# A change to a kernel

A Trainium2 kernel in raw Bass. Each change is traced through the code before it is run; then its result is given, and at the end why.

## The inputs

From the reference program:

~~~python
D_MODEL = 1024
BATCH = 1
SEQ = 512
DEPTH = 2
A_HEADS = 16
A_KV_HEADS = 4
A_HEAD_DIM = 64
A_REP = A_HEADS // A_KV_HEADS
IDX_HEADS = 8
IDX_DIM = 64
IDX_TOPK_MAX = 256
Q_BLOCK = 128
A_Q = A_HEADS * A_HEAD_DIM
A_KV = A_KV_HEADS * A_HEAD_DIM
A_IN = A_Q + 2 * A_KV + IDX_HEADS * IDX_DIM + IDX_DIM + IDX_HEADS
A_SPLITS = (A_Q, A_Q + A_KV, A_Q + 2 * A_KV, A_Q + 2 * A_KV + IDX_HEADS * IDX_DIM,
            A_Q + 2 * A_KV + IDX_HEADS * IDX_DIM + IDX_DIM)
B_HEADS = 4
B_DK = D_MODEL // 2 // B_HEADS
B_DV = D_MODEL // B_HEADS
B_GATE_RANK = 16
B_GATE_TAU = 16.0
B_CHUNK = 64
B_QK = B_HEADS * B_DK
B_V = B_HEADS * B_DV
B_IN = 2 * B_QK + 2 * B_V + B_GATE_RANK
B_SPLITS = (B_QK, 2 * B_QK, 2 * B_QK + B_V, 2 * B_QK + 2 * B_V)
D_FF = 4 * D_MODEL
ROPE_THETA = 500000.0
ROT_DIM = A_HEAD_DIM // 4
LN_EPS = 1e-5
RMS_EPS = 1e-6
DN_ALPHA = (2 * DEPTH) ** 0.25
DN_BETA = (8 * DEPTH) ** -0.25
N_A_LAYERS = (DEPTH + 1) // 2
N_B_LAYERS = DEPTH // 2
DEPTH_2 = 1
def setup_inputs(seed=0):
    out = dict(first_inputs(seed))
    for name, value in second_inputs(seed + 1).items():
        if name != "x":
            out[name + "_2"] = value
    return out
def setup_inputs(seed=0):
    import zlib
    import numpy as np
    out = dict(_drawn_inputs(seed))
    spreads = {}
    factors = {'b_b_a': 5.668,
     'b_g_norm': 8.0,
     'norm_mix_g_2': 8.0,
     'q_norm_g_2': 8.0,
     'k_norm_g_2': 8.0,
     'conv_b_2': 200.0,
     'mlstm_norm_g_2': 31.79,
     'norm_ffn_g_2': 11.503,
     'final_norm_g_2': 22.954}
    for name, (base, spread) in spreads.items():
        noise = np.random.default_rng([zlib.crc32(name.encode()), seed]).standard_normal(out[name].shape)
        drawn = base * np.exp(spread * noise) if base else spread * noise
        out[name] = jnp.asarray(drawn.astype(out[name].dtype))
    for name, factor in factors.items():
        out[name] = (out[name] * factor).astype(out[name].dtype)
    return out
~~~

## The kernel

This version passes the check below. Parts that the changes do not touch are left out, as marked.

~~~python
from contextlib import ExitStack
import numpy as np
import concourse.bass as bass
from concourse import mybir
F = mybir.dt.float32
R = mybir.dt.float32r
I32 = mybir.dt.int32
U8 = mybir.dt.uint8
ALU = mybir.AluOpType
ACT = mybir.ActivationFunctionType
AX = mybir.AxisListType.X
P = 128
T = 4
SEQ = 512
# ... lines 15 to 23 left out
C_ID, C_CB, C_CBT, C_ONE, C_INV, C_RC, C_RS = 0, 128, 256, 384, 512, 520, 776
C_END = 1032
def constants():
# ... lines 27 to 33 left out
    inv = np.float32(10000.0) ** (-np.arange(0, 32, 2, dtype=np.float32) / np.float32(32))
# ... lines 35 to 48 left out
        self.sem, self.n, self.value = sem, 0, {}
    def up(self, *names):
        self.n += 1
        for name in names:
            self.value[name] = self.n
        return self.sem, 1
    def at(self, name):
        return self.sem, self.value.get(name, 0)
# ... lines 57 to 63 left out
    def wait_ge(self, sem, value):
        if value > self.seen.get(sem.name, 0):
            self.seen[sem.name] = value
            self.engine.wait_ge(sem, value)
class Count:
    def wait_ge(self, sem, value):
        return self
    def then_inc(self, sem, by):
        return self
# ... lines 73 to 77 left out
class Banks:
    def __init__(self):
        self.of, self.read = {}, {}
        self.restart()
    def restart(self):
        self.order, self.user, self.before = list(range(8)), [None] * 8, {}
    def take(self, name, hold=False):
        b = self.order.pop(0)
        if not hold:
            self.order.append(b)
        self.before[name], self.user[b], self.of[name] = self.user[b], name, b
        return b
    def drop(self, name):
        self.order.append(self.of[name])
    def free(self, name, sem):
        return self.read.get(self.before[name], (sem, 0))
# ... lines 94 to 104 left out
    def take(self, prepare, look=1):
        i = self.used
        while i in self.ada_of:
            i += 1
        self.used = i + 1
        self.reach(prepare, look)
        return i
# ... lines 112 to 226 left out
def program(nc, x, positions, a_w_in, a_w_o, b_w_in, b_w_a2, b_b_a, b_g_norm, b_w_o, ln_mix_g, ln_mix_b,
# ... lines 228 to 231 left out
    with ctx:
        def sb(name, shape, dt=F):
            return ctx.enter_context(nc.sbuf_tensor(name, shape, dt))
        def sem(name):
            return ctx.enter_context(nc.semaphore(name))
        h = sb("h", [P, T, D])
        xh = sb("xh", [P, 8, SEQ], R)
        xl = sb("xl", [P, 8, SEQ], R)
# ... lines 240 to 242 left out
        with nc.sbuf_tensor("rz", [P, T, 1024], F) as rz:
            pass
        uh = sb("uh", [P, 2, 4, SEQ], R)
        with nc.sbuf_tensor("pl", [P, 8, SEQ], F) as pl:
            pass
        ul = sb("ul", [P, 2, 4, SEQ], R)
        C = sb("C", [P, C_END])
# ... lines 250 to 259 left out
        rot = sb("rot", [P, 2, T, 16])
        iw = sb("iw", [P, T, 8])
        m8 = sb("m8", [P, 8])
        att = sb("att", [P, 3, 16, T])
# ... lines 264 to 272 left out
        with nc.sbuf_tensor("A", [P, 13344], F) as A:
# ... lines 274 to 279 left out
        bank = [ctx.enter_context(nc.psum_tensor(f"bank{i}", [P, 512], F)) for i in range(8)]
        sums = nc.dram_tensor("sums", (8, 2, T, P), F, kind="Internal").ap()
        s_gemm = Signal(sem("s_gemm"))
        s_turn = Signal(sem("s_turn"))
        s_mm = Signal(sem("s_mm"))
        s_high = Signal(sem("s_high"))
        s_xhigh = Signal(sem("s_xhigh"))
        s_act = Signal(sem("s_act"))
        s_low = Signal(sem("s_low"))
        s_xlow = Signal(sem("s_xlow"))
        s_xhalf = Signal(sem("s_xhalf"))
        s_row = Signal(sem("s_row"))
        s_step = Signal(sem("s_step"))
        s_plow = Signal(sem("s_plow"))
        s_pool = Signal(sem("s_pool"))
        s_raw = [sem(f"s_raw{i}") for i in range(NRAW)]
        s_h = [sem(f"s_h{t}") for t in range(T)]
        s_in = sem("s_in")
        s_ident = sem("s_ident")
        s_first = sem("s_first")
        s_gb = sem("s_gb")
        s_sums = sem("s_sums")
        s_inv = sem("s_inv")
        s_out = sem("s_out")
        signals = [s_gemm, s_turn, s_mm, s_high, s_xhigh, s_act, s_low, s_xlow, s_xhalf, s_row, s_step, s_plow, s_pool]
        G_WA2, G_M2, G_QK, G_FIN = 5, 9, 11, 12
        banks = Banks()
        chunks, slot_of, ada_of, mixed, core2 = weight_plan(a_w_in, a_w_o, b_w_in, b_w_o, mlp_w_up, mlp_w_down, w_ada_2, w_in_2, w_out_2,
                                            w_gate_2, w_up_2, w_down_2)
        slots = [(wh[:, 0], wl[:, 0]), (wh[:, 1], wl[:, 1]), (wh2, wl2), (wh3, wl3), (wal[:, 0], wal[:, 1])]
# ... lines 310 to 321 left out
        ident = C[:, C_ID:C_ID + P]
# ... lines 323 to 340 left out
        small_loads = [(posi[:, :], posn), (A[:, 12288:13312], lmask), (col(0, 80), cols[:, 0:80]), (col(256, 64), cols[:, 80:144]),
                       (GNC, cols[:, 192:200]), (MNC, cols[:, 200:204]), (BADA, cols[:, 144:192]),
                       (GB, gate_b_2[0].partition_broadcast(P))]
# ... lines 344 to 358 left out
        cosd, sind = rot[:, 0, :, :], rot[:, 1, :, :]
        qT = A[:, 0:4096].rearrange("p (j s) -> p j s", j=8)
# ... lines 361 to 365 left out
        tmp = A[:, 9216:11264].rearrange("p (t n) -> p t n", t=T)
# ... lines 367 to 369 left out
        picked = gb[:, 1024:1536]
        rel = [A[:, 11264 + 512 * i:11776 + 512 * i] for i in range(4)]
        def by_pool(i):
# ... lines 373 to 379 stand in the diff
        gk_ = A[:, 2048:4096].rearrange("p (h s) -> p h s", h=4)
        gv = A[:, 4096:8192].rearrange("p (t n) -> p t n", t=T)
        bb = A[:, 8192:10240].rearrange("p (h s) -> p h s", h=4)
# ... lines 383 to 407 left out
        PB2 = [rawf[:, 4096 + 512 * i:4608 + 512 * i] for i in range(3)] + [pl[:, 3]]
# ... lines 409 to 423 left out
        def tensor_program(pe):
# ... lines 425 to 433 left out
            def turn(key, src, nt, ready):
                for j in range(nt):
                    b = banks.take((key, j))
                    w.wait_ge(*banks.free((key, j), s_act.sem))
# ... lines 438 to 440 left out
                    step.then_inc(*s_turn.up((key, j)))
            def gemm_tok(key, n, x_key, ticks=0, last_ticks=None, after=None, before=None, x_ready=None):
# ... lines 443 to 445 left out
                while k0 < 8:
# ... lines 447 to 452 left out
                    for t in range(T):
# ... lines 454 to 457 left out
                        if k0 == 0:
                            w.wait_ge(*banks.free((key, t), s_act.sem))
                        for k in range(nk):
# ... lines 461 to 463 left out
                            w.wait_ge(*s_xlow.at(x_ready(t, kk) if x_ready else (x_key, kk)))
# ... lines 465 to 478 left out
            def gemm_T(key, x_key, ticks=0, at_end=None):
# ... lines 480 to 484 left out
                for j in range(max(1, ncol // P)):
                    o = bank[banks.take((key, j))][0:n, :]
                    w.wait_ge(*banks.free((key, j), s_act.sem))
                    c = slice(j * P, j * P + n)
                    for k in range(8):
                        w.wait_ge(*s_xlow.at((x_key, k)))
# ... lines 491 to 500 left out
            def panel_row(key, hi, lo, k0, ready, nk, first, i, t):
                for c in range(2):
                    H, L = parts(i[c])[0:2]
                    if first:
                        banks.take((key, t, c))
                        w.wait_ge(*banks.free((key, t, c), s_act.sem))
# ... lines 507 to 524 left out
            def turn_row(key, t, src, ready):
                for q in range(4):
                    name = (key, t // 2, q)
                    if t % 2 == 0:
                        banks.take(name, True)
                        w.wait_ge(*banks.free(name, s_act.sem))
# ... lines 531 to 551 left out
            def cross(row_key, hi, lo, k0, k_ready, nk, first, x_key, groups, src, ready):
# ... lines 553 to 565 left out
                for p in range(2):
                    cols = slice(256 * p, 256 * p + 256)
                    for key, i in taken if p == 0 else taken[2:] + taken[:2]:
                        H, L, nk_, ncol = parts(i)
                        n, nj = min(P, ncol), max(1, ncol // P)
                        if p == 0:
                            w.wait_ge(*low_of(i))
                            for j in range(nj):
                                banks.take((key, j), True)
                                w.wait_ge(*banks.free((key, j), s_act.sem))
                        for k in range(8):
                            w.wait_ge(*s_xlow.at((x_key, p, k)))
# ... lines 578 to 590 left out
            def first_half(key, hi, lo, ready, look=1):
# ... lines 592 to 594 left out
                for c in range(2):
# ... lines 596 to 598 left out
                    for t in range(T):
                        o = bank[banks.of[key, t, c]][:, :]
                        w.wait_ge(*banks.free((key, t, c), s_act.sem))
# ... lines 602 to 608 left out
            def first_by_pairs(key, x_key, src, ready):
                i = [cur.take(skip), cur.take(skip, 2)]
                for p in range(2):
                    for c in range(2):
                        H, L, nk, ncol = parts(i[c])
                        w.wait_ge(*low_of(i[c]))
                        for t in (2 * p, 2 * p + 1):
                            b = banks.take((key, t, c), True)
                            w.wait_ge(*banks.free((key, t, c), s_act.sem))
                            for k in range(nk):
                                w.wait_ge(*s_xlow.at((x_key, p, k)))
# ... lines 620 to 627 left out
            def ada_sum():
                while cur.owed:
                    r = cur.owed.pop()
                    b = banks.take(("ada", r))
                    w.wait_ge(*banks.free(("ada", r), s_act.sem))
# ... lines 633 to 637 left out
            def ada_turn():
                while summed:
                    r = summed.pop()
                    b = banks.take(("adaT", r))
                    w.wait_ge(*banks.free(("adaT", r), s_act.sem))
# ... lines 643 to 645 left out
                    step.then_inc(*s_turn.up(("adaT", r)))
            def down(key, n, nf, last=False, look=1):
# ... lines 648 to 650 left out
                else:
                    for c in range(2):
# ... lines 653 to 655 left out
                        w.wait_ge(*s_xlow.at((key, "u", n)))
                        for t in range(T):
                            name = ((key, "down", n), t, c)
                            o = bank[banks.take(name)][:, :]
                            w.wait_ge(*banks.free(name, s_act.sem))
# ... lines 661 to 667 left out
                s_gemm.mark((key, "u read", n))
# ... lines 669 to 674 left out
            def attend(key, bufs, PTs, qv, kv_, vv_, nheads, grp, causal, q_ready):
                N = nheads * T // 2
# ... lines 677 to 679 left out
                def scores(u):
# ... lines 681 to 684 left out
                    for i in (2 * u, 2 * u + 1):
                        w.wait_ge(*banks.free((key, "s", i), s_act.sem))
# ... lines 687 to 693 left out
                def turn_p(i):
                    n = width(i // 2 % T)
                    b = banks.take((key, "p", i))
                    w.wait_ge(*banks.free((key, "p", i), s_act.sem))
                    if key == "A":
                        w.wait_ge(*s_act.at((key, "exp", i)))
                    else:
                        w.wait_ge(*(s_pool if by_pool(i) else s_step).at((key, "norm", i)))
                    for kb in range(n // P):
                        step = pe.transpose(bank[b][:, kb * P:(kb + 1) * P], bufs[i % NB][:, kb * P:(kb + 1) * P], ident)
                    step.then_inc(*s_turn.up((key, "p", i)))
                def outs(j, g):
                    if g == 0:
                        banks.take((key, "o", j), True)
                        w.wait_ge(*banks.free((key, "o", j), s_act.sem))
# ... lines 709 to 715 left out
                        for p in range(2):
                            step = pe.matmul(o[64 * p:64 * p + 64, c], vv_(kb, (2 * j + p) // grp), PTs[p][:, kb, c],
                                             start=kb == 0, stop=kb == last)
# ... lines 719 to 724 stand in the diff
                        scores(u)
                    g = u - lag
# ... lines 727 to 732 stand in the diff
                    yield
            def warm(n):
                b = banks.take(("warm", n))
                w.wait_ge(*banks.free(("warm", n), s_act.sem))
                w.wait_ge(s_ident, 16)
                for _ in range(n):
                    step = pe.transpose(bank[b][:, 0:P], ident, ident)
                step.then_inc(*s_turn.up(("warm", n)))
                banks.read["warm", n] = s_turn.at(("warm", n))
# ... lines 742 to 753 left out
            w.wait_ge(*banks.free("ikT", s_act.sem))
            w.wait_ge(*s_act.at(("ik", 0)))
            for t in range(T):
                step = pe.transpose(bank[b][:, t * 72:(t + 1) * 72], ikf[:, t * P:(t + 1) * P], ident[0:72, 0:72])
            step.then_inc(*s_turn.up("ikT"))
            turn("iqT", tmp, 4, s_step.at("rot iq"))
            turn("ikT2", kd1, 1, s_step.at("rot ik"))
            for t in range(1, T):
                n = P * (t + 1)
                for hh in range(8):
                    half = slice(64 * (hh % 2), 64 * (hh % 2) + 64)
                    b = banks.take(("index", t, hh))
                    w.wait_ge(*banks.free(("index", t, hh), s_act.sem))
# ... lines 767 to 774 left out
            jobs.append(later("kT", kd, s_pool.at("rot k")))
            gemm_tok(("q", 0), 512, "x", 2)
            jobs.append(later(("qT", 0), tmp, s_pool.at("rot q")))
            def a_ready(hd):
                return [s_act.at((("qT", hd // 8), 3)), s_act.at(("kT", 3)), s_act.at(("kv", T - 1))]
            heads = attend("A", PB1, PT1, qT, kT, lambda kb, g: vt[:, kb, g * 64:g * 64 + 64], 16, 4, True, a_ready)
            gemm_tok(("q", 1), 512, "x", 2, after=lambda t: t and next(heads))
            assert not jobs
            for n, _ in enumerate(heads):
                if n == 1:
                    turn(("qT", 1), tmp, 4, s_pool.at("rot q1"))
# ... lines 786 to 793 left out
            for q in range(4):
                b = banks.take(("zz", q))
                w.wait_ge(*banks.free(("zz", q), s_act.sem))
# ... lines 797 to 801 left out
            def levels():
                for i in range(len(UNITS) + 4):
                    if 0 <= i - 3 < len(UNITS):
# ... lines 805 to 807 left out
                        w.wait_ge(*banks.free(("lv", i - 3), s_act.sem))
# ... lines 809 to 819 left out
            def decays(c):
                yield from idle(2)
                b = banks.take(("kdT", c))
                w.wait_ge(*banks.free(("kdT", c), s_act.sem))
# ... lines 824 to 826 left out
                step.then_inc(*s_turn.up(("kdT", c)))
            def chunks_of_gla():
# ... lines 829 to 832 left out
                for c in range(4):
                    QE, KD, AT = wb[c % 2], wb[2 + c % 2], ATs[c]
                    for f in range(2):
                        if c < 3:
                            b = banks.take(("st", c, f), True)
                            w.wait_ge(*banks.free(("st", c, f), s_act.sem))
# ... lines 839 to 845 left out
                        w.wait_ge(*banks.free(("go", c, f), s_act.sem))
# ... lines 847 to 1057 left out
        def scalar_program(act):
# ... lines 1059 to 1061 left out
            def high(i):
# ... lines 1063 to 1065 left out
                if i == 0:
                    w.wait_ge(s_first, 16)
                    act.activation(wh[:, 0, 0:n // 2], raw[:, 0, 0:n // 2], ACT.Copy).then_inc(*s_high.up("first"))
                    w.wait_ge(*landed(i))
                    act.activation(wh[:, 0, n // 2:n], raw[:, 0, n // 2:n], ACT.Copy).then_inc(*s_high.up(i))
# ... lines 1071 to 1074 left out
                if lent.get(i) == "o1":
                    w.wait_ge(*s_mm.at(("A", "o", 7, 1)))
                    if slot_of[i] == 3:
                        w.wait_ge(*s_xlow.at(("A", "o", 7)))
                elif lent.get(i) == "o2":
                    w.wait_ge(*s_turn.at(("y", "row", T - 1)))
                elif lent.get(i) == "o3":
                    w.wait_ge(*s_turn.at(("ymT", 3)))
                act.activation(slots[slot_of[i]][0][:, 0:n], raw[:, i % NRAW, 0:n], ACT.Copy).then_inc(*s_high.up(i))
            def turned_to(key, nt, dst):
                for j in range(nt):
                    w.wait_ge(*s_turn.at((key, j)))
                    act.activation(dst[:, j, :], bank[banks.of[key, j]][:, :], ACT.Copy).then_inc(*s_act.up((key, j)))
# ... lines 1088 to 1129 left out
            def scaled(dst, ps, gain, shift, k, signal, name):
                if shift is None:
                    act.activation(dst, ps, ACT.Copy, scale=gain[:, k:k + 1]).then_inc(*signal.up(name))
                else:
                    act.activation(dst, ps, ACT.Identity, bias=shift[:, k:k + 1], scale=gain[:, k:k + 1]).then_inc(*signal.up(name))
            def half(x_key, p, gain, shift):
                for k in range(8):
                    name, n = ((x_key, p, k // 2), 2) if p < 2 else ((x_key, "alone", p, k // 4), 4)
                    m = SEQ // n
                    w.wait_ge(*s_turn.at(name))
                    ps = bank[banks.of[name]][:, (k % n) * m:(k % n) * m + m]
                    if k > 3:
                        w.wait_ge(*s_xlow.at((x_key, p, k - 4)))
                    elif p:
                        w.wait_ge(*s_xlow.at((x_key, 0 if p < 3 else 2, k + 4)))
# ... lines 1145 to 1147 left out
                    else:
                        scaled(xh[:, k, span(p)], ps, gain, shift, k, s_xhigh, (x_key, p, k))
# ... lines 1150 to 1169 left out
            def copy_to(name, dst, ps, scale=1.0):
                act.activation(dst, ps, ACT.Copy, scale=scale).then_inc(*s_act.up(name))
                banks.read[name] = s_act.at(name)
            def rms_sum(key, t, junk, x_key=None):
                w.wait_ge(*s_row.at((key, "h", t)))
                w.wait_ge(*s_act.now())
                if x_key and t > 1:
                    w.wait_ge(*s_turn.at((x_key, "row", t - 2)))
                act.activation(junk, h[:, t, :], ACT.Square, accum_out=ssq[:, t, 0:1]).then_inc(*s_act.up((key, "sq", t)))
            def rms_row(key, t, dst):
                w.wait_ge(*s_row.at((key, "root", t)))
                w.wait_ge(*s_act.at((key, "sq", t)))
                act.activation(dst(t), h[:, t, :], ACT.Copy, scale=ln_rs[:, t:t + 1]).then_inc(*s_act.up((dst_name[key], t)))
            def mlp(key, look):
                def evict(j, ps, n, q):
                    i = 2 * q + j
                    if n:
                        w.wait_ge(*s_xlow.at((key, "u4", n - 1, i)))
                    act.activation(rb[:, i, :], ps, ACT.Relu).then_inc(*s_act.up((key, "relu", n, i)))
                    banks.read[(key, "up", n, q), j] = s_act.at((key, "relu", n, i))
                    w.wait_ge(*s_step.at((key, "square", n, i)))
                    if n > 1:
                        w.wait_ge(*s_gemm.at((key, "u read", n - 2)))
                    act.activation(uh[:, n % 2, i, :], rb[:, i, :], ACT.Copy).then_inc(*s_xhigh.up((key, "u", n, i)))
# ... lines 1194 to 1202 left out
                        ada_copy()
            def ada_copy():
                while cur.owed:
# ... lines 1206 to 1217 stand in the diff
                            hd = 2 * j + i % 2
                            pb = bufs[i % NB][:, 0:P * (t + 1) if causal else SEQ]
                            w.wait_ge(*s_step.at((key, "max", i)))
                            act.activation(pb, pb, ACT.Exp, bias=nmx[:, hd, t:t + 1], scale=-1.0,
                                           accum_out=sm[:, hd, t:t + 1]).then_inc(*s_act.up((key, "exp", i)))
                    g = u - lag
                    if 0 <= g < N:
                        j, t = g // T, g % T
                        n = P * (t + 1) if causal else SEQ
                        w.wait_ge(*s_turn.at((key, "p", 2 * g)))
                        if j:
                            w.wait_ge(*s_mm.at((key, "o", j - 1, t // 2)))
# ... lines 1230 to 1241 stand in the diff
                    name = ("x", "alone", t, q)
                    w.wait_ge(*s_turn.at(name))
                    act.activation(xh[:, 4 * q:4 * q + 4, t * P:(t + 1) * P], bank[banks.of.get(name, 0)][:, :].rearrange("p (k s) -> p k s", k=4),
                                   ACT.Copy).then_inc(*s_xhigh.up(("x", t, q)))
# ... lines 1246 to 1252 left out
            gemm_tok("iq", 512, lambda t, ps: copy_to(("iq", t), tmp[:, t, :], ps))
            gemm_T("ik", lambda j, ps: copy_to(("ik", 0), ikf, ps))
            pi = bank[banks.of["ikT"] if "ikT" in banks.of else 0][:, 0:72 * T].rearrange("p (t n) -> p t n", t=T)
            w.wait_ge(*s_turn.at("ikT"))
            for q in range(2):
                act.activation(kd1[:, :, q * 64:(q + 1) * 64], pi[:, :, 0:64], ACT.Copy).then_inc(*s_act.up())
            copy_to("ikT", iw[:, :, :], pi[:, :, 64:72], 8.0 ** -0.5)
# ... lines 1260 to 1262 left out
            for t in range(1, T):
                n = P * (t + 1)
                for hh in range(8):
# ... lines 1266 to 1270 left out
                    banks.read["index", t, hh] = s_act.at(("index", t, hh))
                    n_rel += 1
            def evict_kv(t, ps):
# ... lines 1274 to 1276 left out
                for q in range(2):
                    act.activation(kv_[:, :, q, :], pk, ACT.Copy).then_inc(*s_act.up())
                copy_to(("kv", t), vt[:, t, :], ps[:, 256:512])
            def later(key, nt, dst):
                yield from idle(3)
                turned_to(key, nt, dst)
            gemm_tok("kv", 512, evict_kv, 3)
            jobs.append(later("kT", 4, kT))
# ... lines 1285 to 1292 stand in the diff
            for n, _ in enumerate(heads):
                if n == 1:
                    turned_to(("qT", 1), 4, qT[:, 4:8, :])
            first_half(3)
# ... lines 1297 to 1300 left out
            copy_to(("al", 0), alow, bank[banks.of["al", 0]][0:16, :])
            def evict_qk(n, j):
                i = 2 * n + j
                w.wait_ge(*s_gemm.at((("qk", n), j)))
                copy_to((("qk", n), j), gq[:, i, :] if i < 4 else gk_[:, i - 4, :], bank[banks.of[("qk", n), j]][:, :],
# ... lines 1306 to 1321 left out
            def levels():
                for i in range(len(UNITS) + 4):
                    if i < len(UNITS) and UNITS[i][1] < 7:
                        w.wait_ge(*s_pool.at(("lv", i)))
# ... lines 1326 to 1332 left out
            def decays(c):
# ... lines 1334 to 1346 left out
                w.wait_ge(*s_turn.at(("kdT", c)))
                copy_to(("kdT", c), KD, bank[banks.of.get(("kdT", c), 0)][:, :].rearrange("p (h s) -> p h s", h=4))
# ... lines 1349 to 1419 left out
            def gates(d):
                p = slice(32 * d, 32 * d + 4)
                w.wait_ge(*s_turn.at(("gi", d)))
                w.wait_ge(*(s_act.at(("kT2", 1)) if d == 0 else s_turn.at(("gc", 0))))
                act.activation(A[p, 0:512], bank[banks.of.get(("gi", d), 0)][0:4, :], ACT.Copy).then_inc(*s_act.up(("gi", d)))
                banks.read["gi", d] = s_act.at(("gi", d))
                w.wait_ge(*s_turn.at(("gf", d)))
# ... lines 1427 to 1429 left out
                w.wait_ge(*s_turn.at(("gc", d)))
                act.activation(acol[:, d, :, :], bank[b][:, 0:16].rearrange("p (t h) -> p t h", t=T), ACT.Copy).then_inc(*s_act.up(("acol", d)))
# ... lines 1432 to 1434 left out
            def small_jobs():
# ... lines 1436 to 1443 left out
                w.wait_ge(*s_turn.at(("qT2", 3)))
# ... lines 1445 to 1604 left out
        def vector_program(dve):
# ... lines 1606 to 1679 left out
            def split(x_key, p, k):
# ... lines 1681 to 1685 left out
                else:
                    w.wait_ge(*s_xhigh.at((x_key, p, k)))
                dve.tensor_tensor(xl[:, k, span(p)], m, X.bitcast(F), ALU.subtract).then_inc(*s_xlow.up((x_key, p, k), (x_key, k)))
# ... lines 1689 to 1727 left out
            def affine(x_key, e, n_gb):
                t, q = AFF[e]
                w.wait_ge(s_gb, 16 * n_gb)
                w.wait_ge(*s_turn.at((x_key, t // 2, 3)))
# ... lines 1732 to 1774 left out
            def ada_sum():
                while summed:
                    r = summed.pop()
                    w.wait_ge(*s_turn.at(("adaT", r)))
                    sums = bank[banks.of.get(("adaT", r), 0)][:, :].rearrange("p (j g r) -> p g j r", j=4, g=4)
                    for q in range(2):
                        m, bc = (v.rearrange("p (g j) -> p g j", j=4)
                                 for v in (mod_cols[2 * r + q], BADA[:, 16 * r + 8 * q:16 * r + 8 * q + 8]))
                        dve.tensor_tensor(m, sums[:, 2 * q:2 * q + 2, :, 0], bc, ALU.add).then_inc(*s_step.up(("mod", r)))
                    banks.read["adaT", r] = s_step.at(("mod", r))
            def add_down(key, n):
                def evict(t, c, ps, name):
# ... lines 1787 to 1789 left out
                    banks.read[name] = s_row.at(name)
                return evict
            def mlp(key, x_key, n_gb, look):
                def evict_up(j, n, q):
# ... lines 1794 to 1797 left out
                    w.wait_ge(*s_xhigh.at((key, "u", n, i)))
                    dve.tensor_tensor(ul[:, n % 2, i, :], r, uh[:, n % 2, i, :].bitcast(F), ALU.subtract).then_inc(
                        *s_xlow.up((key, "u4", n, i), (key, "u", n)))
                def evict_first(t, c, ps, name):
# ... lines 1802 to 1804 left out
                    banks.read[name] = s_row.at(name)
# ... lines 1806 to 1834 left out
                dve.tensor_tensor(view[:, :, :, 0:16], ta, tb, ALU.add).then_inc(*s_step.up(name))
            def attend(key, bufs, PTs, nheads, causal, emit, pt1_ready):
                N = nheads * T // 2
                NB = len(bufs)
# ... lines 1839 to 1845 stand in the diff
                        for i in (2 * u, 2 * u + 1):
                            hd = 2 * j + i % 2
                            b = banks.of[key, "s", i]
                            pb, nm = bufs[i % NB][:, 0:n], nmx[:, hd, t:t + 1]
                            w.wait_ge(*s_mm.at((key, "s", i)))
                            if i >= NB:
                                w.wait_ge(*s_turn.at((key, "p", i - NB)))
# ... lines 1853 to 1860 left out
                            banks.read[key, "s", i] = s_step.at((key, "max", i))
                    g = u - 1
                    if key == "A":
                        if 0 <= g < N and g % T == T - 1:
                            j = g // T
                            w.wait_ge(*s_act.at((key, "exp", 2 * g + 1)))
                            dve.reciprocal(rc[:, 2 * j:2 * j + 2, :], sm[:, 2 * j:2 * j + 2, :]).then_inc(*s_step.up((key, "rc", j)))
                    elif 0 <= g < N:
                        j, t = g // T, g % T
                        for i in (2 * g, 2 * g + 1):
                            hd = 2 * j + i % 2
                            w.wait_ge(*s_act.at((key, "exp", i)))
                            dve.reciprocal(rc[:, hd, t:t + 1], sm[:, hd, t:t + 1]).then_inc(*s_step.up((key, "rc", i)))
                            if not by_pool(i):
                                pb = bufs[i % NB][:, 0:P * (t + 1) if causal else SEQ]
                                w.wait_ge(*s_step.at((key, "rc", i)))
                                dve.tensor_scalar(pb, pb, rc[:, hd, t:t + 1], None, ALU.mult).then_inc(*s_step.up((key, "norm", i)))
                    g = u - lag
                    if 0 <= g < N:
# ... lines 1880 to 1882 left out
                        w.wait_ge(*s_turn.at((key, "p", i)))
# ... lines 1884 to 1891 left out
                        banks.read[key, "p", i] = s_step.at((key, "pt", i))
                    g = u - lag - 2
                    if key == "B" and 0 <= g < N and g % T == T - 1:
                        j = g // T
# ... lines 1896 to 1912 stand in the diff
            for t in range(T):
                for q in range(2):
                    name, c = ("x", "alone", t, q), slice(t * P, (t + 1) * P)
                    w.wait_ge(*s_xhigh.at(("x", t, q)))
                    dve.tensor_tensor(xl[:, 4 * q:4 * q + 4, c], bank[banks.of.get(name, 0)][:, :].rearrange("p (k s) -> p k s", k=4),
                                      xh[:, 4 * q:4 * q + 4, c].bitcast(F), ALU.subtract).then_inc(
                                          *s_xlow.up(("x", t, q), *([("x", k) for k in range(4 * q, 4 * q + 4)] if t == T - 1 else [])))
                    banks.read[name] = s_xlow.at(("x", t, q))
# ... lines 1921 to 1932 left out
            dve.tensor_scalar(nn, nn, MAGIC, None, ALU.subtract).then_inc(*s_step.up())
# ... lines 1934 to 1946 left out
            dve.tensor_scalar(sind[:, :, 0:8], sind[:, :, 8:16], -1.0, None, ALU.mult).then_inc(*s_step.up("rot"))
# ... lines 1948 to 1955 left out
            rotary("rot iq", tmp.rearrange("p t (g k) -> p t g k", k=64), 8)
            gemm_T("ik")
            w.wait_ge(*s_act.at("ikT"))
            w.wait_ge(*s_step.at("rot iq"))
            rotary("rot ik", kd1.rearrange("p t (g k) -> p t g k", k=64), 2)
# ... lines 1961 to 1977 left out
            def top_k():
                for t in range(1, T):
# ... lines 1980 to 1990 left out
                        if t == T - 1 and r in (11, 13, 15):
                            next(heads)
                        yield
# ... lines 1994 to 2000 stand in the diff
            gemm_tok(("q", 0), None, 2)
            gemm_tok(("q", 1), None, 2)
            assert not jobs
# ... lines 2004 to 2009 left out
            for q in range(4):
                w.wait_ge(*s_mm.at(("zz", q)))
                dve.tensor_scalar(zz[:, q, :], bank[banks.of["zz", q]][:, :], BA[:, q:q + 1], None, ALU.add).then_inc(*s_step.up(("zz", q)))
                banks.read["zz", q] = s_step.at(("zz", q))
# ... lines 2014 to 2021 left out
            dve.scalar_tensor_tensor(zz, zz, 0.0, z2, ALU.min, ALU.subtract).then_inc(*s_step.up())
# ... lines 2023 to 2066 left out
            def decays(c):
# ... lines 2068 to 2073 left out
                if c < 3:
                    dve.tensor_tensor(KD, bl.broadcast_to([P, 4, P]), bb[:, :, cs], ALU.subtract).then_inc(*s_step.up(("kdiff", c)))
# ... lines 2076 to 2139 left out
            def normed_row(t):
                hv = h[:, t, :]
                w.wait_ge(s_gb, 16 * G_M2)
                dve.scalar_tensor_tensor(hv, hv, mv[:, t, 0:1], gb[:, 0:D], ALU.subtract, ALU.mult).then_inc(*s_row.up())
# ... lines 2144 to 2351 left out
                dve.tensor_tensor(ul[:, 0, j, :], ps, uh[:, 0, j, :].bitcast(F), ALU.subtract).then_inc(*s_xlow.up(("B", "o", j)))
# ... lines 2353 to 2371 left out
            for j in range(4):
                w.wait_ge(*s_xhigh.at(("ymT", j)))
                dve.scalar_tensor_tensor(ul[:, 1, j, :], bank[banks.of["ymT", j]][:, :], MNC[:, j:j + 1], uh[:, 1, j, :].bitcast(F),
                                         ALU.mult, ALU.subtract).then_inc(*s_xlow.up(("ymT", j)))
# ... lines 2376 to 2445 left out
            for n in range(len(FG) + 1):
                if n < len(FG):
                    for q in range(FG[n][1] // 2):
                        def evict_up(j):
# ... lines 2450 to 2454 left out
                            w.wait_ge(*s_xhigh.at(("m3", "u", nu, j)))
                            dve.tensor_tensor(ul[:, n % 2, i, :], gx, uh[:, n % 2, i, :].bitcast(F), ALU.subtract).then_inc(
# ... lines 2457 to 2476 left out
        def gpsimd_program(pool):
            w = Waits(pool)
            def rotary(name, view, nh):
                ta = pl[:, 0, 0:nh * 16 * T].rearrange("p (t g k) -> p t g k", t=T, k=16)
                tb = pl[:, 1, 0:nh * 16 * T].rearrange("p (t g k) -> p t g k", t=T, k=16)
                cv = cosd.unsqueeze(2).broadcast_to([P, T, nh, 16])
                sv = sind.unsqueeze(2).broadcast_to([P, T, nh, 16])
                pool.tensor_tensor(ta, view[:, :, :, 0:16], cv, ALU.mult).then_inc(*s_pool.up())
                pool.tensor_tensor(tb[:, :, :, 0:8], view[:, :, :, 8:16], sv[:, :, :, 0:8], ALU.mult).then_inc(*s_pool.up())
                pool.tensor_tensor(tb[:, :, :, 8:16], view[:, :, :, 0:8], sv[:, :, :, 8:16], ALU.mult).then_inc(*s_pool.up())
                w.wait_ge(*s_pool.now())
                pool.tensor_tensor(view[:, :, :, 0:16], ta, tb, ALU.add).then_inc(*s_pool.up(name))
            def attend(key, bufs, nheads, causal):
                NB = len(bufs)
                rc = att[:, 2, 0:nheads, :]
                for i in range(nheads * T):
# ... lines 2493 to 2496 left out
                    w.wait_ge(*s_step.at((key, "rc", i)))
                    pool.tensor_scalar(pb, pb, rc[:, hd, t:t + 1], None, ALU.mult).then_inc(*s_pool.up((key, "norm", i)))
            def load_two(g_, b_):
                pool.dma_start(gb[:, 0:D], g_.partition_broadcast(P)).then_inc(s_gb, 16)
                pool.dma_start(gb[:, D:2 * D], b_.partition_broadcast(P)).then_inc(s_gb, 16)
            def low(i):
# ... lines 2503 to 2506 left out
                pool.tensor_tensor(L[:, 0:n], raw[:, i % NRAW, 0:n], H[:, 0:n].bitcast(F), ALU.subtract).then_inc(*s_plow.up(i))
            low(5)
            w.wait_ge(*s_act.at(("kv", T - 1)))
            w.wait_ge(*s_step.at("rot ik"))
            rotary("rot k", kd.rearrange("p t (g k) -> p t g k", k=64), 8)
# ... lines 2512 to 2514 left out
            w.wait_ge(*s_pool.at("rot k"))
            rotary("rot q", tmp.rearrange("p t (g k) -> p t g k", k=64), 8)
            low(8)
            low(9)
# ... lines 2519 to 2524 stand in the diff
            load_two(ln_mlp_g[0], ln_mlp_b[0])
            w.wait_ge(*s_gemm.at((("m1", "down", 7), T - 1, 1)))
            pool.dma_start(wa2, b_w_a2[0]).then_inc(s_gb, 16)
            for i, (c, n) in enumerate(UNITS):
# ... lines 2529 to 2538 left out
                pool.tensor_tensor(w_[:, :, :, 1, :], bv[:, :, :, 1, :], ref, ALU.subtract).then_inc(*s_pool.up())
                pool.tensor_tensor(w_[:, :, :, 0, :], ref, bv[:, :, :, 0, :], ALU.subtract).then_inc(*s_pool.up(("lv", i)))
# ... lines 2541 to 2547 left out
            pool.dma_start(gqn, q_norm_g_2[0].partition_broadcast(P)).then_inc(s_gb, 16)
            pool.dma_start(gkn, k_norm_g_2[0].partition_broadcast(P)).then_inc(s_gb, 16)
            attend("B", PB2, 8, False)
            w.wait_ge(*s_step.at(("ym", T - 1)))
            pool.dma_start(fg, final_norm_g_2.partition_broadcast(P)).then_inc(s_gb, 16)
        def sync_program(sp):
            w = Waits(sp)
            def fetch(i):
                src, nk, ncol = chunks[i]
                dst = raw[:, i % NRAW, 0:nk * ncol].rearrange("p (k n) -> p k n", k=nk)
                if i == 0:
                    sp.dma_start(dst[:, 0:nk // 2], src[:, 0:nk // 2]).then_inc(s_first, 16)
                    sp.dma_start(dst[:, nk // 2:], src[:, nk // 2:]).then_inc(s_raw[0], 16)
# ... lines 2561 to 2576 stand in the diff
                if t == 0:
                    fetch(0)
            fetch(1)
            for dst, src in small_loads:
                sp.dma_start(dst, src).then_inc(s_in, 16)
# ... lines 2582 to 2592 left out
            for t in range(T):
                w.wait_ge(*s_row.at(("out", t)))
                sp.dma_start(out[0, t * P:(t + 1) * P, :], facc[:, t, :]).then_inc(s_out, 16)
            sp.wait_ge(s_out, 16 * T)
# ... lines 2597 to 2646 left out
~~~

## The check

Each version is built for the chip and then run in the instruction-level simulator with its race detector on. The run must end, and the outputs must be finite and agree with the reference within bounds. A version can fail by a data race, a semaphore race, a deadlock, NaN or inf, wrong values, a read of memory that it has not written, or a refusal by the build. The simulator fills memory that was never written with NaN and refuses most reads of bytes that still belong to an earlier tile.

## Change 1, to the kernel above

~~~diff
--- before.py
+++ after.py
@@ -373,7 +373,8 @@
             return i % 2 == 0
         PB1 = [rz[:, i // 2, 512 * (i % 2):512 * (i % 2) + 512] for i in range(8)]
         LAG = 2
-        ob, inv = [tmp[:, 0], tmp[:, 1]], [tmp[:, 2], tmp[:, 3]]
+        inv = [tmp[:, i] for i in range(3)]
+        rows_inv = [tmp[0:8, 3, P * i:P * i + P] for i in range(4)]
         PT1 = [kd, gb[:, :].rearrange("p (t n) -> p t n", t=T)]
         wa2 = A[0:16, 2048:2560]
         gq = A[:, 0:2048].rearrange("p (h s) -> p h s", h=4)
@@ -719,6 +720,12 @@
                     step.then_inc(*s_mm.up((key, "o", j, g)))
                     if g:
                         banks.drop((key, "o", j))
+                def turn_inverses(j):
+                    b = banks.take((key, "rcT", j))
+                    w.wait_ge(*banks.free((key, "rcT", j), s_act.sem))
+                    w.wait_ge(*s_step.at((key, "rc", j)))
+                    pe.transpose(bank[b][0:8, 0:P], att[:, 2, 2 * j:2 * j + 2, :].rearrange("p g t -> p (g t)"),
+                                 ident).then_inc(*s_turn.up((key, "rcT", j)))
                 lag = LAG
                 for u in range(N + lag + 3):
                     if u < N:
@@ -727,6 +734,8 @@
                     if 0 <= g < N:
                         turn_p(2 * g)
                         turn_p(2 * g + 1)
+                        if key == "A" and g % T == T - 1:
+                            turn_inverses(g // T)
                     g = u - lag - 2
                     if 0 <= g < N and g % 2:
                         outs(g // T, g % T // 2)
@@ -1206,12 +1215,15 @@
                     r = cur.owed.pop()
                     w.wait_ge(*s_mm.at(("ada", r)))
                     copy_to(("ada", r), ada_rows, bank[banks.of["ada", r]][:, :])
+            def divided(j):
+                w.wait_ge(*s_pool.at(("A", "div", j)))
+                act.activation(xh[:, j, :], pl[:, j], ACT.Copy).then_inc(*s_xhigh.up(("A", "o", j)))
             def attend(key, bufs, PTs, nheads, causal, emit, pt1_ready):
                 N = nheads * T // 2
                 NB = len(bufs)
                 nmx, sm = att[:, 0, 0:nheads, :], att[:, 1, 0:nheads, :]
                 lag = LAG
-                for u in range(N + lag + (5 if key == "A" else 3)):
+                for u in range(N + lag + (9 if key == "A" else 3)):
                     if u < N:
                         j, t = u // T, u % T
                         for i in (2 * u, 2 * u + 1):
@@ -1230,12 +1242,14 @@
                         copy_to((key, "pt", 2 * g), PTs[0][:, 0:n // P, t * P:(t + 1) * P],
                                 bank[banks.of[key, "p", 2 * g]][:, 0:n].rearrange("p (k q) -> p k q", q=P))
                         banks.read[key, "p", 2 * g] = s_act.at((key, "pt", 2 * g))
-                    g = u - lag - (3 if key == "A" else 2)
+                    g = u - lag - 2
                     if 0 <= g < N and g % T == T - 1:
                         j = g // T
-                        if key == "B":
-                            w.wait_ge(*s_mm.at((key, "o", j, 1)))
+                        w.wait_ge(*s_mm.at((key, "o", j, 1)))
                         emit(j, bank[banks.of[key, "o", j]][:, :])
+                    g = u - lag - 7
+                    if key == "A" and 0 <= g < N and g % T == T - 1:
+                        divided(g // T)
                     yield
             for t in range(T):
                 for q in range(2):
@@ -1285,8 +1299,9 @@
             gemm_tok(("q", 0), 512, lambda t, ps: copy_to((("q", 0), t), tmp[:, t, :], ps), 2)
             jobs.append(later(("qT", 0), 4, qT[:, 0:4, :]))
             def emit_a(j, ps):
-                w.wait_ge(*s_step.at(("A", "ob", j)))
-                act.activation(xh[:, j, :], ob[j % 2], ACT.Copy).then_inc(*s_xhigh.up(("A", "o", j)))
+                w.wait_ge(*s_pool.at("rot q1"))
+                copy_to(("A", "un", j), pl[:, j], ps)
+                banks.read["A", "o", j] = s_act.at(("A", "un", j))
             heads = attend("A", PB1, PT1, 16, True, emit_a, ())
             gemm_tok(("q", 1), 512, lambda t, ps: copy_to((("q", 1), t), tmp[:, t, :], ps), 2, after=lambda t: t and next(heads))
             assert not jobs
@@ -1839,7 +1854,7 @@
                 w.wait_ge(*s_step.now())
                 nmx, sm, rc = (att[:, q, 0:nheads, :] for q in range(3))
                 lag = LAG
-                for u in range(N + lag + (5 if key == "A" else 3)):
+                for u in range(N + lag + (9 if key == "A" else 3)):
                     if u < N:
                         j, t = u // T, u % T
                         n = P * (t + 1) if causal else SEQ
@@ -1896,17 +1911,18 @@
                         w.wait_ge(*s_xhigh.at((key, "o", j)))
                         emit(j, bank[banks.of[key, "o", j]][:, :])
                         banks.read[key, "o", j] = s_xlow.at((key, "o", j))
-                    g = u - lag - 3
+                    g = u - lag - 1
                     if key == "A" and 0 <= g < N and g % T == T - 1:
                         j = g // T
                         w.wait_ge(*s_turn.at((("qT", 1), 3)))
-                        w.wait_ge(*s_mm.at((key, "o", j, 1)))
-                        w.wait_ge(s_inv, 32 * (j + 1))
-                        dve.tensor_tensor(ob[j % 2], bank[banks.of[key, "o", j]][:, :], inv[j % 2], ALU.mult).then_inc(
-                            *s_step.up((key, "ob", j)))
-                        banks.read[key, "o", j] = s_step.at((key, "ob", j))
-                    if key == "A" and 0 <= g - 1 < N and (g - 1) % T == T - 1:
-                        j = (g - 1) // T
+                        w.wait_ge(*s_turn.at((key, "rcT", j)))
+                        if j > 3:
+                            w.wait_ge(s_sums, 16 * (j - 3))
+                        dve.tensor_copy(rows_inv[j % 4], bank[banks.of[key, "rcT", j]][0:8, 0:P]).then_inc(*s_step.up((key, "inv", j)))
+                        banks.read[key, "rcT", j] = s_step.at((key, "inv", j))
+                    g = u - lag - 8
+                    if key == "A" and 0 <= g < N and g % T == T - 1:
+                        j = g // T
                         w.wait_ge(*s_xhigh.at((key, "o", j)))
                         emit(j)
                     yield
@@ -1994,7 +2010,7 @@
                     w.wait_ge(*s_step.at(("replaced", t, 15)))
                     dve.tensor_scalar(s_, w_, -1e38, -BIG, ALU.is_gt, ALU.mult).then_inc(*s_step.up(("bias", t)))
             def emit_a(j):
-                dve.tensor_tensor(xl[:, j, :], ob[j % 2], xh[:, j, :].bitcast(F), ALU.subtract).then_inc(*s_xlow.up(("A", "o", j)))
+                dve.tensor_tensor(xl[:, j, :], pl[:, j], xh[:, j, :].bitcast(F), ALU.subtract).then_inc(*s_xlow.up(("A", "o", j)))
             heads = attend("A", PB1, PT1, 16, True, emit_a, ())
             jobs.append(top_k())
             gemm_tok("kv", None, 3)
@@ -2519,6 +2535,10 @@
             w.wait_ge(*s_act.at((("q", 1), T - 1)))
             w.wait_ge(*s_pool.at("rot q"))
             rotary("rot q1", tmp.rearrange("p t (g k) -> p t g k", k=64), 8)
+            for j in range(8):
+                w.wait_ge(*s_act.at(("A", "un", j)))
+                w.wait_ge(s_inv, 32 * (j + 1))
+                pool.tensor_tensor(pl[:, j], pl[:, j], inv[j % 3], ALU.mult).then_inc(*s_pool.up(("A", "div", j)))
             w.wait_ge(*s_mm.at(("A", "o", 7, 1)))
             load_two(ln_mix_g[0], ln_mix_b[0])
             w.wait_ge(*s_row.at(("x1", "h", T - 1)))
@@ -2561,16 +2581,13 @@
                     return
                 sp.dma_start(dst, src).then_inc(s_raw[i % NRAW], 16)
             def spread(j):
-                w.wait_ge(*s_step.at(("A", "rc", j)))
-                sp.dma_start(sums[j].rearrange("g t q -> q g t"), att[:, 2, 2 * j:2 * j + 2, :],
-                             allow_slow_non_contiguous=True).then_inc(s_sums, 16)
+                w.wait_ge(*s_step.at(("A", "inv", j)))
+                sp.dma_start(sums[j].rearrange("g t q -> (g t) q"), rows_inv[j % 4]).then_inc(s_sums, 16)
                 w.wait_ge(s_sums, 16 * (j + 1))
-                if j > 1:
-                    w.wait_ge(*s_step.at(("A", "ob", j - 2)))
-                else:
-                    w.wait_ge(*s_turn.at((("qT", 1), 3)))
+                if j > 2:
+                    w.wait_ge(*s_pool.at(("A", "div", j - 3)))
                 for p in range(2):
-                    sp.dma_start(inv[j % 2][64 * p:64 * p + 64, :], sums[j, p].rearrange("t q -> (t q)").partition_broadcast(64)).then_inc(s_inv, 16)
+                    sp.dma_start(inv[j % 3][64 * p:64 * p + 64, :], sums[j, p].rearrange("t q -> (t q)").partition_broadcast(64)).then_inc(s_inv, 16)
             sp.dma_start(ident, cst[:, C_ID:C_ID + P]).then_inc(s_ident, 16)
             for t in range(T):
                 sp.dma_start(h[:, t, :], x[0, t * P:(t + 1) * P, :]).then_inc(s_h[t], 16)
~~~

### Trace

1. The hunks in order.
 - Buffers: `ob` goes. `inv` becomes three slices of `tmp`, and `rows_inv` is four [8,128] pieces of `tmp[0:8, 3]`.
 - PE: `turn_inverses(j)` takes a bank ("A","rcT",j) and transposes 8 columns of `att` into it. It is called at `g = u - lag` with g%4 = 3.
 - ACT: `divided(j)` copies `pl[:, j]` to `xh[:, j]`. The "A" emit moves to `u - lag - 2`, `divided` sits at `u - lag - 7`, and the loop is longer by 4.
 - ACT `emit_a`: the PSUM output goes to `pl[:, j]` under ("A","un",j), and the bank's read mark moves to s_act.
 - DVE: the loop is longer by 4. At `u - lag - 1` it copies the transposed rows to `rows_inv[j % 4]`. `emit` moves to `u - lag - 8` and subtracts from `pl[:, j]`.
 - Pool: eight in-place multiplies `pl[:, j] * inv[j % 3]` after "rot q1".
 - SP: `spread` stores `rows_inv` to `sums[j]`, then broadcasts into `inv[j % 3]`.

2. Loop ends. N = 16*4/2 = 32 and lag = 2. On PE, u runs to 36; `turn_inverses(j)` falls at u = 4j+5 (5, 17, 33 for j = 0, 3, 7), and the second `outs` of j at u = 4j+7 (35 for j = 7). On ACT and DVE, u runs to 42. ACT "un" is at u = 4j+7 (35) and `divided` at 4j+12 (40). DVE "inv" is at 4j+6 (34) and `emit` at 4j+13 (41). Every j is reached.

3. Are the new operands legal? The transpose input is `att[:, 2, 2 * j:2 * j + 2, :]` flattened, [128,8] contiguous; the output is `bank[b][0:8, 0:P]`, float32, with the 128x128 `ident`. DVE copies PSUM partitions 0:8 to SBUF partitions 0:8. The Pool multiply has all operands in SBUF (`pl`, `inv`), and the Trainium skill's rule that GpSimd cannot touch PSUM is kept, because ACT does the evacuation. The DMA goes from SBUF [8,128] to `sums[j]` as `(g t) q`, also [8,128]. Legal.

4. Do the values land in the right place? Row 4g+t of the transpose is head 2j+g, query block t. `sums[j, p]` read as `(t q)` gives 512 queries for head 2j+p, broadcast to partitions 64p..64p+63. `outs` writes head 2j+p at `o[64 * p:64 * p + 64, c]`. The product is the same division as before, made after a copy.

5. Is `tmp` still in use when it is overwritten? PE reads it in `turn(("qT", 1), tmp, 4, ...)`, after u = 4. DVE waits `s_turn.at((("qT", 1), 3))` before the first `rows_inv` write. SP waits `("A", "inv", j)` before any `inv` write, so it stands behind the same turn. The Pool rotary and the ACT q1 copies come before that turn through "rot q1". Closed.

6. Reuse of `rows_inv`: j = 4 writes piece 0 after `w.wait_ge(s_sums, 16 * (j - 3))`, that is 16, the store of j = 0. j = 7 waits 64, the store of j = 3. SP waits `s_sums` at 16*(j+1) before the next store, so stores never overlap and the count names one store exactly. Closed.

7. Reuse of `inv`: j = 3 overwrites `inv[0]` after `s_pool.at(("A", "div", 0))`; j = 7 overwrites `inv[1]` after div 4. Pool's div j waits `s_inv` at 32*(j+1). Can a later broadcast meet that wait? Pairs j, j+1 and j+2 may all be in flight on SP's queue, and the Trainium skill warns that DMAs in flight sharing a semaphore can fill each other's count. In the old code, spread(1) needed rc 1, which DVE issues at u = 8 before ob 0. The new depth is three. On silicon the hazard is real in both. The check accepted that exposure already, so the kind of exposure does not change; this remains some risk.

8. `pl`: who else uses these bytes? Pool's rotary scratch is `pl[:, 0]` and `pl[:, 1]`; `emit_a` waits `s_pool.at("rot q1")`, the last layer-one use. Each row j is written once by ACT; Pool waits ("A","un",j); ACT's `divided` waits ("A","div",j); DVE waits `s_xhigh.at((key, "o", j))` before its read. `ul` takes the space after `pl` is released; its printed writes are DVE subtractions in later stages, behind the DVE reads of `pl`. `PB2`'s `pl[:, 3]` is layer two. The placement of the top-k rows and of the lent weight slots is left out, so no claim is made on them. The printed guard for slot 3 still waits ("A","o",7) on s_xlow, which now follows div 7 and the last `inv` read.

9. `xh[:, j]` and `xl[:, j]` held x for the q1 product. div j waits un j, un waits "rot q1", and that waits `s_act.at((("q", 1), T - 1))`, the last q1 eviction. The PE reads of x for q1 are therefore finished before `divided` writes. Closed.

10. Removed waits: DVE no longer waits `s_mm` for ("A","o",j), but it no longer reads that bank. ACT does, and the now unconditional `w.wait_ge(*s_mm.at((key, "o", j, 1)))` covers both keys. The next user of the bank waits `banks.read["A", "o", j]` = un j.

11. Banks, a middle trip. Around u = 4j+5 the takes are two "s", two "p", rcT, then the held "o". rcT takes a bank from an "s" of u-1, whose max DVE made at u-1. With seven banks rotating, six takes follow (s, s, p, p at the next u, then s, s), and then the first "p" of u = 4j+7 reuses rcT's bank. It waits ("A","inv",j), which DVE makes at its u = 4j+6 from PE work already issued. "o" is dropped at 4j+7 and its bank comes round about two trips later, after ACT's un j. No cycle.

12. Waits across engines for j = 0: exp 7 (ACT u = 3), rc 0 (DVE u = 4), rcT 0 (PE u = 5), inv 0 (DVE u = 6), store and broadcasts (SP), un 0 (ACT u = 7), div 0 (Pool), `divided` (ACT u = 12), `emit` (DVE u = 13). For j = 4 the extra wait is the store of j = 0, and the wait that spread(3) itself has on a division is for div 0. For j = 7, spread needs div 4, which needs un 4 at ACT u = 23. Each arrow points to an earlier trip. Pool's queue between "rot q1" and the gain loads holds only the eight multiplies, and `load_two` still waits ("A","o",7,1). SP's interleaving of `fetch` with `spread` is left out; `spread(0)` already depended on the q1 turn, and later ones move by about two trips.

13. Weighing. The riskiest new access is Pool's in-place multiply on `pl` with rotating `inv`; it is closed by the un and `s_inv` waits before it and by `s_pool.at(("A", "div", j - 3))` in `spread`. What is left is unseen users of `pl` and the shared `s_inv` count. No printed line yields a failure, so the forecast is a pass.

Verdict before the run: it passes the check (chance of passing: 82 in 100).

### Result

The version failed with a semaphore race.

~~~text
SemaphoreRace: SP (I-16218) increments semaphore 125:s_inv from 32 to 48 and is not ordered after Pool (I-16012)'s wait for it >= 32, which can be met by SP (I-16213) (incremented it to 16), SP (I-16214) (incremented it to 32) and also by SP (I-16214) (incremented it to 32) and this update: on hardware the wait may pass after either.
~~~

## Trying a fix

Step 7 found it: Pool's wait for 32 is `div 0`; I-16213 and I-16214 are the broadcasts of `spread(0)`, and I-16218, from 32 to 48, is the first of `spread(1)`. SP must see `s_inv` at `32 * j` before each later pair; `s_sums` already has such a wait.

~~~diff
--- before.py
+++ after.py
@@ -2587,4 +2587,5 @@
                 if j > 2:
                     w.wait_ge(*s_pool.at(("A", "div", j - 3)))
+                w.wait_ge(s_inv, 32 * j)
                 for p in range(2):
                     sp.dma_start(inv[j % 3][64 * p:64 * p + 64, :], sums[j, p].rearrange("t q -> (t q)").partition_broadcast(64)).then_inc(s_inv, 16)
~~~

Each pair of broadcasts now starts after SP has seen both increments of every earlier pair, so an increment that `div j` does not count follows those it counts. The three `inv` buffers stay. SP waits only for DMAs already issued, so no cycle arises; for j = 0 the wait vanishes. What remains is a second fault in left-out lines, likely around `pl` or the lent slots. Chance of passing: 82 in 100.

The patched version passed the check.

The run confirms that ordering each pair of broadcasts after the earlier pairs' increments closes the fault; the patched version was not run on a chip. It cures the fault and keeps the three `inv` slots, but gives up having broadcasts of more than one pair in flight, and SP's later work stands behind that wait. The forecast's likely second fault in left-out lines was a guess; none showed. The run reported no other count.

## Why change 1 failed

Where a wait counts DMA increments, an increment that it does not count is safe only if it is ordered after that wait or after the increments that the wait counted. The message and the Trainium skill's DMA page on shared semaphores rest on this: sixteen engines finish independently. On a chip Pool could multiply by stale `inv` bytes (not run). What protected the old `s_inv` count is not traced here.

The trace in hindsight. Step 7 met the hazard and cited the right warning, then dismissed it with "The check accepted that exposure already, so the kind of exposure does not change". That is a pass of other code used as proof. The order was never traced: the next pair's increments against Pool's wait, or against the increments that the wait counts. The printed wait under `if j > 2` is for the division three back. DVE makes the inverses of j (u = 4j+6) after its `emit` of j - 2 (u = 4j+5), which waits for ACT's `divided(j - 2)` and so for Pool's division j - 2. From j = 2 on, `spread(j)` therefore stands behind the division two back. Neither orders `spread(j + 1)` after Pool's wait in div j. Step 7's "The new depth is three" missed this chain: the third pair follows the first pair's division, and only the next pair stands in neither order.

Its reading that the old rc 1 comes before ob 0 holds in the printed lines, but leaves unexplained why the old kernel passed, so it could not serve as an acquittal. For the same reason "On silicon the hazard is real in both" is not shown for the old code, part of whose SP order is left out.

Step 13 repeated the error: it listed the shared `s_inv` count as left over and then said "No printed line yields a failure". It also called Pool's multiply closed by the un and `s_inv` waits, although that `s_inv` wait is the one that the wrong increments can meet. Step 12 checked only for cycles, which says nothing about which increments meet a wait. The patched version adds the missing order on SP alone.

To carry over. When a DMA destination gains slots, check for each wait on its completion semaphore that every increment the wait does not count is ordered after that wait or after the increments it counts. If several slots may be in flight with neither order, a shared count that is waited on slot by slot is a race even when each slot's bytes are guarded.
